# A change to a kernel

A Trainium2 kernel in raw Bass. Each change is traced through the code before it is run; then its result is given, and at the end why.

## The inputs

From the reference program:

~~~python
D_MODEL = 2048
BATCH = 1
SEQ = 256
DEPTH = 1
SSM_GROUP = 16
SSM_WIDTH = D_MODEL // 2
SSM_GROUPS = SSM_WIDTH // SSM_GROUP
SSM_STATE = 64
DT_MIN = 0.001
DT_MAX = 0.1
N_HEADS = 16
QK_NOPE = 128
QK_ROPE = 64
V_HEAD = 128
Q_LORA = 512
KV_LORA = 512
ROPE_THETA = 10000.0
BLOCK_Q = 128
N_BRANCHES = 2
GATE_WIDTH = N_BRANCHES * D_MODEL
IN_WIDTH = SSM_WIDTH + Q_LORA + KV_LORA + QK_ROPE + GATE_WIDTH
D_FF = -(-8 * D_MODEL // (3 * 256)) * 256
DEEPNORM_ALPHA = (2.0 * DEPTH) ** 0.25
DEEPNORM_BETA = (8.0 * DEPTH) ** -0.25
LN_EPS = 1e-5
RMS_EPS = 1e-6
kernel_name = "hybrid_s5_mla_gated_deepnorm"
~~~

The reference program's inputs, by name, type and shape:

~~~text
x: float32 [1, 256, 2048]
positions: int32 [1, 256]
w_in: float32 [1, 2048, 6208]
ssm_lambda_re: float32 [1, 64, 64]
ssm_lambda_im: float32 [1, 64, 64]
ssm_log_dt: float32 [1, 64]
ssm_b_re: float32 [1, 64, 64, 16]
ssm_b_im: float32 [1, 64, 64, 16]
ssm_c_re: float32 [1, 64, 16, 64]
ssm_c_im: float32 [1, 64, 16, 64]
ssm_d: float32 [1, 64, 16]
w_glu: float32 [1, 1024, 4096]
q_norm_g: float32 [1, 512]
w_uq: float32 [1, 512, 3072]
kv_norm_g: float32 [1, 512]
w_ukv: float32 [1, 512, 4096]
w_out: float32 [1, 2048, 2048]
ln1_g: float32 [1, 2048]
ln1_b: float32 [1, 2048]
w_ffn_gate: float32 [1, 2048, 5632]
w_ffn_up: float32 [1, 2048, 5632]
w_ffn_down: float32 [1, 5632, 2048]
ln2_g: float32 [1, 2048]
ln2_b: float32 [1, 2048]
~~~

## The kernel

This version passes the check below. Parts that the changes do not touch are left out, as marked.

~~~python
from contextlib import ExitStack
import numpy as np
import concourse.bass as bass
from concourse import mybir
P = 128
TOK = 256
D = 2048
SSM_W, LORA, ROPE, HEADS = 1024, 512, 64, 16
GROUP, STATE = 16, 64
D_FF = 5632
ALPHA = 2.0 ** 0.25
LN_EPS, RMS_EPS = 1e-5, 1e-6
SM_SCALE = 1.0 / (192.0 ** 0.5)
KT = D // P
FT = D_FF // P
UT = SSM_W // P
CT = LORA // P
SLAB = 8 * P
RING = 4
HG = HEADS // 4
PAIRS = SSM_W // (2 * GROUP)
FRONT0, FRONT_PER = 0, 4
FRONT_TURNS = 9
HEAD0 = FRONT0 + FRONT_PER * FRONT_TURNS
HEAD_PER, HEAD_HOLE = 24, 5
GLU0 = HEAD0 + HEAD_PER * HG
GLU_PER = 4
OUT0 = GLU0 + GLU_PER * 8
OUT_PER = 8
FFN0 = OUT0 + OUT_PER * 4
FFN_PER, FFN_TURNS = 8, FT // 2
DOWN0 = FFN0 + FFN_PER * FFN_TURNS
DOWN_PER, DOWN_REAL = 24, 22
HEAD_REAL = HEAD_PER - 1
D_HEAD0 = HEAD0
D_GLU0 = D_HEAD0 + HEAD_REAL * HG
D_OUT0 = D_GLU0 + 32
# ... lines 38 to 40 left out
C_ID, C_MASK, C_T, C_ONES, C_INVF, C_HALFPI, C_RMSEPS, C_LNEPS = 0, 128, 384, 640, 768, 769, 770, 771
C_N = 772
# ... lines 43 to 59 left out
class Steps:
# ... lines 61 to 65 left out
    def wait(self):
        self.eng.wait_ge(self.sem, self.base + self.n)
# ... lines 68 to 73 left out
def build(nc, slabs, x, pos, consts, cols, ssm, ssm_b, ssm_c, ln_rows, out):
    with ExitStack() as ctx:
        def sem(name):
            return ctx.enter_context(nc.semaphore(name))
# ... lines 78 to 84 left out
        cst = at("cst", o, [P, C_N]); o += 3104
        col = at("col", o, [P, P_N]); o += 192
        stats = at("stats", o, [P, 2, 4, 6]); o += 192
        moments = at("moments", o, [P, 2, 2]); o += 32
        rstd = at("rstd", o, [P, 2]); o += 32
# ... lines 90 to 93 left out
        rows = at("rows", a0, [P, 2, D])
        gb = at("gb", a0 + 16384, [P, 2, D])
        a1 = a0 + 32768
        cT = at("cT", a1, [P, 2 * CT, 2, TOK], F32R)
        cosT = at("cosT", a1 + 16384, [P, 4, TOK])
        sinT = at("sinT", a1 + 20480, [P, 4, TOK])
        prod = at("prod", a1 + 24576, [P, 4, 2 * TOK])
# ... lines 101 to 112 left out
        qT = at("qT", o, [P, 4, TOK])
        kT = at("kT", o + 4096, [P, 4, TOK]); o += 18432
# ... lines 115 to 126 left out
        sp = at("ssm_small", o, [P, 12, PAIRS]); o += 1536
# ... lines 128 to 135 left out
        squares = at("squares", a1 + 24576, [P, 8, TOK])
        rinv = at("rinv", a2, [P, 2, TOK])
        ps = ctx.enter_context(nc.psum_tensor("ps", [P, 8, 512], F32))
        GEMM, BU, YP, SC, PT, OP = 0, 2, 4, 5, 6, 7
# ... lines 140 to 142 left out
        hi_ready, lo_ready, slab_used = sem("hi_ready"), sem("lo_ready"), sem("slab_used")
        half_done, gemm_free = sem("half_done"), sem("gemm_free")
        in_x = [sem("in_x_left"), sem("in_x_right")]
        in_cst, in_small, in_rows, in_gb = sem("in_cst"), sem("in_small"), sem("in_rows"), sem("in_gb")
# ... lines 147 to 152 left out
        sq_ready, ss_psum, rms_root, c_ready, c_hi, c_lo = (sem(n) for n in (
            "sq_ready", "ss_psum", "rms_root", "c_ready", "c_hi", "c_lo"))
        slots_ready, phase_ready, trig_ready, bu_psum, rotated, states_ready, c_done = (
# ... lines 156 to 164 left out
        glu_tanh, mix_sum, mix_hi, mix_lo = (sem(n) for n in (
# ... lines 166 to 168 left out
        ffn_silu, ffn_prod, act_hi, act_lo, out_ready = (sem(n) for n in (
# ... lines 170 to 172 left out
        def _(sy):
            def load(v, at_dram, s):
                sy.wait_ge(lo_ready, v - (RING - 1))
                sy.dma_start(raw[:, s:s + 1, :], slabs[bass.ds(at_dram, 1)].rearrange("a p n -> p a n")
                             ).then_inc(raw_ready[s], 16)
            def skip(v, s):
                sy.wait_ge(lo_ready, v - (RING - 1))
                sy.sem_inc(raw_ready[s], 16)
            sy.dma_start(xrow[:, :, 0:D // 2], x.rearrange("(t p) d -> p t d", p=P)[:, :, 0:D // 2]).then_inc(in_x[0], 16)
            sy.dma_start(cst[:], consts).then_inc(in_cst, 16)
            sy.dma_start(raw[:, 0:1, :], slabs[0:1].rearrange("a p n -> p a n")).then_inc(raw_ready[0], 16)
            sy.dma_start(xrow[:, :, D // 2:], x.rearrange("(t p) d -> p t d", p=P)[:, :, D // 2:]).then_inc(in_x[1], 16)
# ... lines 185 to 187 left out
            sy.dma_start(col[:], cols).then_inc(in_small, 16)
            sy.dma_start(sp[:, 0:3, :], ssm).then_inc(in_small, 16)
            sy.dma_start(bpar[:], ssm_b).then_inc(in_small, 16)
            sy.dma_start(cP[:], ssm_c).then_inc(in_small, 16)
            sy.dma_start(posi[:], pos.to_broadcast([P, TOK])).then_inc(in_small, 16)
            with sy.Fori(1, FRONT_TURNS) as i:
                for k in range(FRONT_PER):
                    load(i * FRONT_PER + k, i * FRONT_PER + k, k)
            with sy.Fori(0, HG) as i:
                for k in range(HEAD_PER):
                    v = i * HEAD_PER + HEAD0 + k
                    if k == HEAD_HOLE:
# ... lines 200 to 212 stand in the diff
                for k in range(FFN_PER):
                    load(i * FFN_PER + FFN0 + k, i * FFN_PER + D_FFN0 + k, k % RING)
            sy.wait_ge(h_rows, 4)
            sy.dma_start(gb[:], ln_rows[1:2].rearrange("a b n -> a (b n)").to_broadcast([P, 2 * D])
                         .rearrange("p (b n) -> p b n", b=2)).then_inc(in_gb, 16)
            with sy.Fori(0, 4) as i:
                for k in range(DOWN_PER):
                    v = i * DOWN_PER + DOWN0 + k
# ... lines 221 to 225 left out
            for k in range(4):
                sy.wait_ge(out_ready, k + 1)
                t, h = k // 2, k % 2
                sy.dma_start(out_v[:, t, h * 1024:(h + 1) * 1024],
                             rows[:, t, h * 1024:(h + 1) * 1024]).then_inc(out_stored, 16)
            sy.wait_ge(out_stored, 64)
        def low_part(eng, unit, v, s, empty_after=0):
            eng.wait_ge(hi_ready, v + 1)
            unit.tensor_tensor(wlo[:, s, :], raw[:, s, :], whi[:, s, :].bitcast(F32), ALU.subtract
                               ).then_inc(lo_ready, 1 + empty_after)
        @block.gpsimd
        def _(po):
            nc.gpsimd.memset(bpad[:], 0.0).then_inc(b_padded, 1)
            nc.gpsimd.memset(cslot[:], 0.0).then_inc(b_padded, 1)
            with po.Fori(0, FRONT_TURNS) as i:
                for k in range(FRONT_PER):
                    low_part(po, nc.gpsimd, i * FRONT_PER + FRONT0 + k, k)
            with po.Fori(0, HG) as i:
                for k in range(HEAD_PER):
                    if k != HEAD_HOLE:
                        low_part(po, nc.gpsimd, i * HEAD_PER + HEAD0 + k, k % RING, int(k + 1 == HEAD_HOLE))
# ... lines 247 to 253 stand in the diff
                po.wait_ge(h_rows, 2 * t + 1)
                nc.gpsimd.tensor_tensor(rows[:, t, :], rows[:, t, :], gb[:, 1, :], ALU.add).then_inc(h_rows, 1)
        @block.scalar
        def _(ac):
            st = Steps(ac, act_step)
            def high(i, start, per, k, hole=()):
                if k % per in hole:
                    return
                s = (start + k) % RING
                v = i * per + (start + k)
                if isinstance(i, int) and i == 0 and start + k < RING:
                    ac.wait_ge(raw_ready[s], 16)
                else:
                    ac.wait_ge(raw_ready[s], i * (16 * per // RING) + 16 * ((start + k) // RING + 1))
                    ac.wait_ge(slab_used, v - (RING - 1))
                empty = 0
                while (k + 1 + empty) % per in hole:
                    empty += 1
                nc.scalar.activation(whi[:, s, :], raw[:, s, :], ACT.Copy).then_inc(hi_ready, 1 + empty)
            for k in range(8):
                ac.wait_ge(xt_psum, k + 1)
                nc.scalar.activation(xT[:, 2 * k:2 * k + 2, 0, :],
                                     ps[:, 2 + k % 6, :].rearrange("p (a t) -> p a t", a=2), ACT.Copy).then_inc(xt_hi, 1)
                if k < RING:
                    high(0, 0, FRONT_PER, k)
# ... lines 279 to 306 stand in the diff
                                     bias=cst[:, C_RMSEPS:C_RMSEPS + 1]).then_inc(rms_root, 1)
# ... lines 308 to 315 stand in the diff
            with ac.Fori(0, HG) as i:
                def hp(k):
                    high(i, HEAD0, HEAD_PER, k, (HEAD_HOLE,))
                ac.wait_ge(y_free, i * 2 + 1)
                nc.scalar.activation(bslot[:], bT[:, bass.ds(i * 2, 2)], ACT.Copy).then_inc(slots_ready, 1)
                for g in range(2):
                    nc.scalar.activation(cslot[g * 64:(g + 1) * 64, :, :, g * GROUP:(g + 1) * GROUP],
                                         cP[g * 64:(g + 1) * 64, bass.ds(i * 8, 8)], ACT.Copy).then_inc(slots_ready, 1)
                nc.scalar.activation(uslot[:], zT[:, bass.ds(i * 2 + 10, 2), :], ACT.Copy).then_inc(slots_ready, 1)
                def trig(n):
                    ac.wait_ge(phase_ready, i * 2 + n + 1)
                    nc.scalar.activation(sinT[:], cosT[:], ACT.Sin, scale=TWO_PI).then_inc(trig_ready, 1)
                    ac.wait_ge(trig_ready, i * 6 + 3 * n + 1)
                    nc.scalar.activation(cosT[:], cosT[:], ACT.Abs).then_inc(trig_ready, 1)
                    ac.wait_ge(trig_ready, i * 6 + 3 * n + 2)
                    nc.scalar.activation(cosT[:], cosT[:], ACT.Sin, scale=-TWO_PI,
                                         bias=cst[:, C_HALFPI:C_HALFPI + 1]).then_inc(trig_ready, 1)
                def exps(h):
                    ac.wait_ge(max_ready, i * 4 + h + 1)
                    nc.scalar.activation(prob[:, 0:P], prob[:, 0:P], ACT.Exp, bias=sm[:, 2:3], scale=SM_SCALE,
                                         accum_out=sm[:, 4:5]).then_inc(exp_done, 1)
                    nc.scalar.activation(prob[:, P:384], prob[:, P:384], ACT.Exp, bias=sm[:, 3:4], scale=SM_SCALE,
                                         accum_out=sm[:, 5:6]).then_inc(exp_done, 1)
                def tanh_gate(g):
                    ac.wait_ge(gemm_free, i * 20 + 18 + 12 + g + 1)
                    to = mla[:, bass.ds(i * 4 + g, 1), :] if g < 4 else gate[:, bass.ds(i * 4 + g - 4, 1), :]
                    nc.scalar.activation(to, gsum[:, g % 2:g % 2 + 1, :], ACT.Tanh, scale=0.5).then_inc(gate_done, 1)
                def copy_pt(h):
                    ac.wait_ge(pt_psum, i * 4 + h + 1)
                    nc.scalar.activation(probT[:], ps[:, PT, 0:384], ACT.Copy).then_inc(pt_copied, 1)
                hp(4)
                trig(0)
# ... lines 348 to 357 stand in the diff
                        copy_pt(g)
            for m in range(UT):
                ac.wait_ge(y_free, m + 2)
                nc.scalar.activation(zT[:, 10 + m, :], zT[:, 10 + m, :], ACT.Gelu_apprx_tanh).then_inc(y_act, 1)
            for m in range(UT):
                ac.wait_ge(y_act, m + 1)
                nc.scalar.activation(yT[:, m, 0, :], zT[:, 10 + m, :], ACT.Copy).then_inc(y_hi, 1)
            with ac.Fori(0, 8) as i:
                for e in range(2):
                    high(i, GLU0, GLU_PER, 2 * e + RING)
                    high(i, GLU0, GLU_PER, 2 * e + 1 + RING)
                    ac.wait_ge(gemm_free, i * 4 + 98 + 2 * e + 2)
                    nc.scalar.activation(tmpB[:, 1, :], tmpB[:, 1, :], ACT.Tanh, scale=0.5).then_inc(glu_tanh, 1)
                    ac.wait_ge(mix_sum, i * 2 + e + 1)
                    nc.scalar.activation(mixT[:, bass.ds(i * 2 + e, 1), 0, :], tmpB[:, 4:5, :], ACT.Copy,
                                         scale=0.5).then_inc(mix_hi, 1)
# ... lines 374 to 376 left out
            ac.wait_ge(var_ready, 1)
            nc.scalar.activation(rstd[:], moments[:, :, 1], ACT.Sqrt, bias=cst[:, C_LNEPS:C_LNEPS + 1]).then_inc(root_ready, 1)
            for k in range(KT):
                ac.wait_ge(h_f32, k + 1)
                nc.scalar.activation(hT[:, k, 0, :], tmp[:, k % 4, :], ACT.Copy).then_inc(h_hi, 1)
            with ac.Fori(0, FFN_TURNS) as i:
                for e in range(2):
                    high(i, FFN0, FFN_PER, 4 * e + RING)
                    high(i, FFN0, FFN_PER, 4 * e + 1 + RING)
                    ac.wait_ge(gemm_free, i * 4 + 138 + 2 * e + 1)
# ... lines 387 to 389 left out
                    ac.wait_ge(ffn_prod, i * 2 + e + 1)
                    nc.scalar.activation(act[:, bass.ds(i * 2 + e, 1), 0, :], tmp[:, 3:4, :], ACT.Copy).then_inc(act_hi, 1)
# ... lines 392 to 397 left out
            ac.wait_ge(var_ready, 2)
            nc.scalar.activation(rstd[:], moments[:, :, 1], ACT.Sqrt, bias=cst[:, C_LNEPS:C_LNEPS + 1]).then_inc(root_ready, 1)
        @block.tensor
        def _(pe):
            mm = nc.tensor.matmul
# ... lines 403 to 435 left out
            def front_turn(i, first):
                for e in range(2):
                    bank_free(i * 2 + e)
                    for h in range(2):
                        v = i * 4 + 2 * e + h
                        weights_in(v)
                        if first and e == 0:
                            pe.wait_ge(xt_lo, 4 * h + 4)
# ... lines 444 to 450 stand in the diff
                    pe.wait_ge(sq_ready, CT * n + m + 1)
                    ins = mm(ps[:, SC, n * TOK:(n + 1) * TOK], cst[:, C_ONES:C_ONES + P], squares[:, CT * n + m, :],
                             start=(m == 0), stop=(m == CT - 1), skip_group_check=True)
                ins.then_inc(ss_psum, 1)
            pe.wait_ge(b_padded, 6)
            for c in range(2):
                for q in range(2):
                    for n in range(4):
                        ins = nc.tensor.transpose(ps[:, 2 + q, n * P:(n + 1) * P],
                                                  bpad[:, c, (4 * q + n) * P:(4 * q + n + 1) * P], ident)
# ... lines 461 to 467 stand in the diff
                def latent_tiles(k, m, n_tiles, src0, extra=0):
                    weights_in(v0 + k)
                    for b in range(n_tiles):
                        bank_free(m0 + m + b)
                        ins = feature_tile((m + b) % 2, k % RING, CT * b, cT, range(src0, src0 + CT), True, True, None)
                        if b < n_tiles - 1:
                            ins.then_inc(half_done, 1)
                    ins.then_inc(slab_used, 1 + extra)
                def b_product(b):
                    if b == 0:
                        pe.wait_ge(slots_ready, i * 4 + 4)
                    pe.wait_ge(rotated, i * 4 + b + 1)
                    for e in range(2):
                        q = 2 * (b % 2) + e
                        for c in range(2):
                            ins = mm(ps[:, BU + e, c * TOK:(c + 1) * TOK], bslot[32 * q:32 * q + 32, b // 2, c, :],
                                     uslot[32 * q:32 * q + 32, b // 2, :], start=True, stop=True)
                    ins.then_inc(bu_psum, 1)
                def c_product(b):
                    pe.wait_ge(states_ready, i * 4 + b + 1)
# ... lines 488 to 494 left out
                    ins.then_inc(c_done, 1)
                def score(h):
# ... lines 497 to 501 left out
                    for q, (c0, n) in enumerate(((0, P), (P, 2 * P))):
                        o_ = ps[:, SC, c0:c0 + n]
# ... lines 504 to 507 left out
                def turn_probs(h):
# ... lines 509 to 511 left out
                    nc.tensor.transpose(ps[:, PT, 2 * P:3 * P], prob[:, 2 * P:3 * P], ident).then_inc(pt_psum, 1)
# ... lines 513 to 520 left out
                def gate_tile(g):
                    bank_free(m0 + 12 + g)
                    for h in range(2):
                        k = 8 + 2 * g + h
                        weights_in(v0 + k)
                        ins = feature_tile(g % 2, k % RING, 0, xT, range(8 * h, 8 * h + 8), h == 0, h == 1, None)
                        ins.then_inc(slab_used, 1)
# ... lines 528 to 534 left out
                for h in range(2):
# ... lines 536 to 542 left out
                    ins.then_inc(slab_used, 1)
# ... lines 544 to 549 left out
                gate_tile(1)
                values(0)
                turn_probs(1)
                score(2)
                gate_tile(2)
# ... lines 555 to 571 stand in the diff
                for e in range(4):
                    bank_free(i * 4 + (98 + e))
                    weights_in(i * GLU_PER + (GLU0 + e))
                    for kt in range(UT):
                        if isinstance(i, int) and e == 0:
                            pe.wait_ge(y_lo, kt + 1)
                        ins = feature_tile(e % 2, e, kt, yT, (kt,), kt == 0, kt == UT - 1, None)
                    ins.then_inc(slab_used, 1)
# ... lines 580 to 588 stand in the diff
                            bank_free(i * 2 + 130 + t)
                        ins = row_tile(t, k % RING, t, mixT, (2 * k, 2 * k + 1), k == 0, k == OUT_PER - 1)
# ... lines 591 to 596 stand in the diff
                    if k >= 6 and t == 0:
                        pe.wait_ge(h_f32, 2 * (k - 6) + 2)
                    for a in range(2):
                        ins = nc.tensor.transpose(ps[:, 2 + k % 6, a * TOK + t * P:a * TOK + (t + 1) * P],
                                                  rows[:, t, (2 * k + a) * P:(2 * k + a + 1) * P], ident)
                ins.then_inc(h_psum, 1)
            def ffn_turn(i, first):
                for e in range(4):
                    bank_free(i * 4 + 138 + e)
                    for h in range(2):
# ... lines 607 to 613 left out
                        ins.then_inc(slab_used, 1)
# ... lines 615 to 618 left out
            with pe.Fori(0, 4) as i:
                for k in range(DOWN_REAL):
# ... lines 621 to 627 left out
                    ins.then_inc(slab_used, 1 + (DOWN_PER - DOWN_REAL) * (k == DOWN_REAL - 1))
        @block.vector
        def _(ve):
            st = Steps(ve, dve_step)
            V = nc.vector
            def tile_sum(out_, bank, slab=None, half=None):
                if slab is not None:
                    ve.wait_ge(slab_used, slab + 1)
                else:
                    ve.wait_ge(half_done, half + 1)
                V.tensor_reduce(out_, ps[:, bank, :].rearrange("p (a t) -> p t a", a=2), mybir.AxisListType.X, ALU.add
                                ).then_inc(gemm_free, 1)
# ... lines 640 to 648 left out
            st(V.tensor_tensor(w[0], im, dt, ALU.mult)); st.wait()
            st(V.tensor_scalar(w[0], w[0], INV_2PI, None, ALU.mult)); st.wait()
            st(V.tensor_scalar(w[1], w[0], MAGIC, None, ALU.add)); st.wait()
            st(V.tensor_scalar(w[1], w[1], MAGIC, None, ALU.subtract)); st.wait()
            V.tensor_tensor(theta, w[0], w[1], ALU.subtract).then_inc(ssm_phase, 1)
            st(V.tensor_tensor(w[2], re, re, ALU.mult))
            st(V.tensor_tensor(w[3], im, im, ALU.mult)); st.wait()
            st(V.tensor_tensor(w[2], w[2], w[3], ALU.add)); st.wait()
# ... lines 657 to 659 left out
            st(V.tensor_tensor(sn, mag, sn, ALU.mult)); st.wait()
            st(V.tensor_scalar(cs, cs, -1.0, None, ALU.add)); st.wait()
            st(V.tensor_tensor(w[0], cs, re, ALU.mult))
            st(V.tensor_tensor(w[1], sn, im, ALU.mult)); st.wait()
            st(V.tensor_tensor(w[0], w[0], w[1], ALU.add))
            st(V.tensor_tensor(w[4], sn, re, ALU.mult))
            st(V.tensor_tensor(w[3], cs, im, ALU.mult)); st.wait()
            st(V.tensor_tensor(w[1], w[4], w[3], ALU.subtract))
            st(V.tensor_tensor(w[0], w[0], w[2], ALU.mult)); st.wait()
            st(V.tensor_tensor(w[1], w[1], w[2], ALU.mult)); st.wait()
# ... lines 670 to 675 left out
            st(V.tensor_tensor(pr[3], bpar[:, 0], wide(w[1]), ALU.mult)); st.wait()
            ve.wait_ge(b_padded, 2)
            for g in range(2):
                half = slice(64 * g, 64 * g + 64)
                for c, (one, two, op) in enumerate(((0, 1, ALU.subtract), (2, 3, ALU.add))):
                    V.tensor_tensor(bpad[half, c].rearrange("p (a b) -> p a b", a=PAIRS)[:, :, g * GROUP:(g + 1) * GROUP],
                                    pr[one][half], pr[two][half], op).then_inc(b_padded, 1)
            st(V.tensor_scalar(cP[:, :, 1, :], cP[:, :, 1, :], -1.0, None, ALU.mult))
            st(V.tensor_copy(ang[:, 0, :], posi[:])); st.wait()
            st(V.tensor_scalar(ang[:, 0, :], ang[:, 0, :], cst[:, C_INVF:C_INVF + 1], None, ALU.mult)); st.wait()
            st(V.tensor_scalar(ang[:, 1, :], ang[:, 0, :], INV_2PI, MAGIC, ALU.mult, ALU.add)); st.wait()
            st(V.tensor_scalar(ang[:, 1, :], ang[:, 1, :], MAGIC, None, ALU.subtract)); st.wait()
# ... lines 688 to 694 stand in the diff
            def rotate(t1, t2, out1, out2, signal, before=None):
                a, b, c, d = (prod[:, n, 0:TOK] for n in range(4))
                st(V.tensor_tensor(a, t1, cosr, ALU.mult))
                st(V.tensor_tensor(b, t2, sinr, ALU.mult))
                st(V.tensor_tensor(c, t1, sinr, ALU.mult))
                st(V.tensor_tensor(d, t2, cosr, ALU.mult)); st.wait()
                st(V.tensor_tensor(out1, a, b, ALU.subtract))
                ins = V.tensor_tensor(out2, c, d, ALU.add)
# ... lines 703 to 709 left out
            for n in range(2):
                ve.wait_ge(rms_root, n + 1)
                st(V.reciprocal(rinv[:, n, :], rinv[:, n, :])); st.wait()
                for m in range(CT * n, CT * n + CT):
                    V.scalar_tensor_tensor(zT[:, m, :], zT[:, m, :], col[:, P_CG + m:P_CG + m + 1], rinv[:, n, :],
                                           ALU.mult, ALU.mult).then_inc(c_ready, 1)
            for m in range(8):
                ve.wait_ge(c_hi, m + 1)
# ... lines 718 to 724 stand in the diff
                V.memset(start[:, n:n + 1], 0.0).then_inc(s_, 1)
            with ve.Fori(0, HG) as i:
                st.enter(i, DVE_HEAD_STEPS)
                v0, m0 = i * HEAD_PER + HEAD0, i * 20 + 18
                xR, xI = scan[:, 0], scan[:, 1]
                sR, sI = states[:, 0], states[:, 1]
                def phases(n):
                    for e in range(4):
                        th = sp[:, 4, bass.ds(i * 8 + (4 * n + e), 1)]
                        st(V.tensor_scalar(sinT[:, e, :], tvals, th, MAGIC, ALU.mult, ALU.add))
                    st.wait()
                    st(V.tensor_scalar(sinT[:], sinT[:], MAGIC, None, ALU.subtract)); st.wait()
                    for e in range(4):
# ... lines 738 to 780 stand in the diff
                                                 uslot[:, n, :], col[:, bass.ds(i * 2 + (P_D + n), 1)],
                                                 ps[:, YP, 0:TOK], ALU.mult, ALU.add)
                    ins.then_inc(y_free, 1)
                def softmax_max(h):
                    ve.wait_ge(scores, i * 4 + h + 1)
                    V.memset(start[:, 4:5], 0.0)
                    st(V.tensor_tensor_reduce(prob[:, 0:P], ps[:, SC, 0:P], cst[:, C_MASK + P:C_MASK + 2 * P], 1.0,
                                              NEG, ALU.add, ALU.max, sm[:, 0:1]))
                    st(V.tensor_tensor_reduce(prob[:, P:384], ps[:, SC, P:384], cst[:, C_MASK:C_MASK + 2 * P], 1.0,
                                              NEG, ALU.add, ALU.max, sm[:, 1:2])); st.wait()
                    V.tensor_scalar(sm[:, 2:4], sm[:, 0:2], -SM_SCALE, None, ALU.mult).then_inc(max_ready, 1)
                def normalise(h):
                    ve.wait_ge(exp_done, i * 8 + 2 * h + 2)
                    st(V.reciprocal(sm[:, 4:6], sm[:, 4:6])); st.wait()
                    st(V.tensor_scalar(prob[:, 0:P], prob[:, 0:P], sm[:, 4:5], None, ALU.mult))
                    V.tensor_scalar(prob[:, P:384], prob[:, P:384], sm[:, 5:6], None, ALU.mult).then_inc(prob_ready, 1)
                def gate_sum(g):
                    if g >= 2:
                        ve.wait_ge(gate_done, i * 8 + g - 1)
                    tile_sum(gsum[:, g % 2, :], g % 2, v0 + 9 + 2 * g)
                def head_out(h):
                    ve.wait_ge(o_psum, i * 4 + h + 1)
# ... lines 803 to 814 stand in the diff
                ve.wait_ge(gemm_free, m0 + 10)
                rotate(prod[:, 0, TOK:], prod[:, 1, TOK:], qr[:, 0, :], qr[:, 1, :], qk_ready)
                ve.wait_ge(half_done, i * 6 + 6)
                V.tensor_copy(vT[:, 0, :], ps[:, 0, :]).then_inc(gemm_free, 1)
# ... lines 819 to 851 stand in the diff
            for m in range(UT):
                ve.wait_ge(y_hi, m + 1)
                V.tensor_tensor(yT[:, m, 1, :], zT[:, 10 + m, :], yT[:, m, 0, :].bitcast(F32), ALU.subtract).then_inc(y_lo, 1)
            with ve.Fori(0, 8) as i:
                st.enter(i, DVE_GLU_STEPS)
                for e in range(2):
# ... lines 858 to 862 left out
                    st(V.scalar_tensor_tensor(tmpB[:, 2, :], tmpB[:, 1, :], 1.0, tmpB[:, 0, :], ALU.add, ALU.mult)); st.wait()
                    st(V.scalar_tensor_tensor(tmpB[:, 3:4, :], gate[:, bass.ds(kt, 1), :], 1.0, tmpB[:, 2:3, :],
                                              ALU.add, ALU.mult)); st.wait()
# ... lines 866 to 871 left out
                    ins.then_inc(mix_lo, 1)
                    ve.wait_ge(mix_lo, kt + 1)
            st.leave(8, DVE_GLU_STEPS)
            def residual_panel(i, m, half0, v_last):
                for t in range(2):
                    if t == 0:
                        ve.wait_ge(half_done, i + half0 + 1)
                    else:
                        ve.wait_ge(slab_used, v_last + 1)
                    r_ = rows[:, t, bass.ds(i * 512, 512)]
                    ins = V.scalar_tensor_tensor(r_, r_, ALPHA, ps[:, t, :], ALU.mult, ALU.add)
                    ins.then_inc(gemm_free, 1)
                    ve.wait_ge(gemm_free, m + t + 1)
                    st(V.bn_stats(stats[:, t, bass.ds(i, 1), :].rearrange("p a b -> p (a b)"), r_))
            def statistics():
                st.wait()
# ... lines 888 to 902 stand in the diff
            st(V.reciprocal(rstd[:], rstd[:])); st.wait()
            for t in range(2):
                V.tensor_scalar(rows[:, t, :], rows[:, t, :], moments[:, t, 0:1], rstd[:, t:t + 1], ALU.subtract,
                                ALU.mult).then_inc(normed, 1)
            def h_low(k):
                ve.wait_ge(h_hi, k + 1)
                V.tensor_tensor(hT[:, k, 1, :], tmp[:, k % 4, :], hT[:, k, 0, :].bitcast(F32), ALU.subtract).then_inc(h_lo, 1)
# ... lines 910 to 921 left out
            with ve.Fori(0, FFN_TURNS) as i:
                for e in range(2):
# ... lines 924 to 937 left out
                    ins = V.tensor_tensor(act[:, bass.ds(n, 1), 1, :], tmp[:, 3:4, :],
                                          act[:, bass.ds(n, 1), 0, :].bitcast(F32), ALU.subtract)
                    ins.then_inc(act_lo, 1)
                    ve.wait_ge(act_lo, n + 1)
            ve.wait_ge(h_rows, 4)
# ... lines 943 to 951 stand in the diff
                down_turn(i, False)
            st.leave(3, DVE_DOWN_STEPS)
            down_turn(3, True)
# ... lines 955 to 967 stand in the diff
    if k >= SLAB:
        return t.reshape(m // P, P, k // SLAB, SLAB).transpose(0, 2, 1, 3).reshape(-1, P, SLAB)
    n = SLAB // k
    return t.reshape(m // P // n, n, P, k).transpose(0, 2, 1, 3).reshape(-1, P, SLAB)
def blocks_for_rows(w):
    return w.reshape(-1, 2, P, 512).transpose(0, 2, 1, 3).reshape(-1, P, SLAB)
def pack_slabs(w_in, w_uq, w_ukv, w_glu, w_out, w_gate, w_up, w_down):
# ... lines 975 to 978 left out
    half = ROPE // 2
# ... lines 980 to 1047 left out
~~~

## The check

Each version is built for the chip and then run in the instruction-level simulator with its race detector on. The run must end, and the outputs must be finite and agree with the reference within bounds. A version can fail by a data race, a semaphore race, a deadlock, NaN or inf, wrong values, a read of memory that it has not written, or a refusal by the build. The simulator fills memory that was never written with NaN and refuses most reads of bytes that still belong to an earlier tile.

## Change 1, to the kernel above

~~~diff
--- before.py
+++ after.py
@@ -200,13 +200,20 @@
                         skip(v, k % RING)
                     else:
                         load(v, i * HEAD_REAL + D_HEAD0 + k - (k > HEAD_HOLE), k % RING)
-            sy.wait_ge(slab_used, GLU0)
-            sy.dma_start(rows[:], x.rearrange("(t p) d -> p t d", p=P)).then_inc(in_rows, 16)
-            sy.dma_start(gb[:], ln_rows[0:1].rearrange("a b n -> a (b n)").to_broadcast([P, 2 * D])
-                         .rearrange("p (b n) -> p b n", b=2)).then_inc(in_gb, 16)
-            with sy.Fori(0, (FFN0 - GLU0) // 4) as i:
+            with sy.Fori(0, 4) as i:
                 for k in range(4):
                     load(i * 4 + GLU0 + k, i * 4 + D_GLU0 + k, k)
+                sy.wait_ge(slab_used, GLU0)
+                sy.dma_start(rows[:, :, bass.ds(i * 512, 512)],
+                             x.rearrange("(t p) d -> p t d", p=P)[:, :, bass.ds(i * 512, 512)]).then_inc(in_rows, 16)
+            with sy.Fori(0, 4) as i:
+                for k in range(4):
+                    load(i * 4 + (GLU0 + 16) + k, i * 4 + (D_GLU0 + 16) + k, k)
+                sy.dma_start(gb[:, :, bass.ds(i * 512, 512)],
+                             ln_rows[0:1, :, bass.ds(i * 512, 512)].to_broadcast([P, 2, 512])).then_inc(in_gb, 16)
+            with sy.Fori(0, 8) as i:
+                for k in range(4):
+                    load(i * 4 + OUT0 + k, i * 4 + D_OUT0 + k, k)
             for k in range(FFN_PER):
                 load(FFN0 + k, D_FFN0 + k, k % RING)
             with sy.Fori(1, FFN_TURNS) as i:
@@ -247,7 +254,7 @@
             with po.Fori(0, 8) as i:
                 for k in range(GLU_PER):
                     low_part(po, nc.gpsimd, i * GLU_PER + GLU0 + k, k)
-            po.wait_ge(in_gb, 16)
+            po.wait_ge(in_gb, 64)
             for t in range(2):
                 po.wait_ge(h_psum, 8)
                 nc.gpsimd.tensor_tensor(rows[:, t, :], rows[:, t, :], gb[:, 0, :], ALU.mult).then_inc(h_rows, 1)
@@ -279,28 +286,32 @@
             ac.wait_ge(in_small, 80)
             ac.wait_ge(in_cst, 16)
             nc.scalar.activation(sp[:, 2, :], sp[:, 2, :], ACT.Exp).then_inc(ssm_exp, 1)
+            high(0, FRONT0, FRONT_PER, RING)
             ac.wait_ge(ssm_phase, 1)
             nc.scalar.activation(sp[:, 3, :], sp[:, 3, :], ACT.Exp).then_inc(ssm_exp, 1)
+            high(0, FRONT0, FRONT_PER, RING + 1)
             ac.wait_ge(ssm_phase, 2)
             nc.scalar.activation(sp[:, 5, :], sp[:, 4, :], ACT.Sin, scale=TWO_PI).then_inc(ssm_trig, 1)
             st(nc.scalar.activation(sp[:, 6, :], sp[:, 4, :], ACT.Abs))
             st.wait()
             nc.scalar.activation(sp[:, 6, :], sp[:, 6, :], ACT.Sin, scale=-TWO_PI,
                                  bias=cst[:, C_HALFPI:C_HALFPI + 1]).then_inc(ssm_trig, 1)
+            high(0, FRONT0, FRONT_PER, RING + 2)
+            high(0, FRONT0, FRONT_PER, RING + 3)
             ac.wait_ge(rope_phase, 1)
             nc.scalar.activation(ropecs[:, 1, :], ang[:, 0, :], ACT.Sin).then_inc(rope_trig, 1)
             st(nc.scalar.activation(ropecs[:, 0, :], ang[:, 0, :], ACT.Abs))
             st.wait()
             nc.scalar.activation(ropecs[:, 0, :], ropecs[:, 0, :], ACT.Sin, scale=-1.0,
                                  bias=cst[:, C_HALFPI:C_HALFPI + 1]).then_inc(rope_trig, 1)
-            with ac.Fori(0, 5) as i:
+            with ac.Fori(1, 5) as i:
                 for k in range(FRONT_PER):
                     high(i, FRONT0, FRONT_PER, k + RING)
             for m in range(8):
                 ac.wait_ge(gemm_free, m + 1)
                 nc.scalar.activation(squares[:, m, :], zT[:, m, :], ACT.Square).then_inc(sq_ready, 1)
-            high(5, FRONT0, FRONT_PER, RING)
-            high(5, FRONT0, FRONT_PER, RING + 1)
+            for k in range(FRONT_PER):
+                high(5, FRONT0, FRONT_PER, k + RING)
             for n in range(2):
                 ac.wait_ge(ss_psum, n + 1)
                 nc.scalar.activation(rinv[:, n, :], ps[:, SC, n * TOK:(n + 1) * TOK], ACT.Sqrt, scale=1.0 / LORA,
@@ -308,8 +319,6 @@
             for m in range(8):
                 ac.wait_ge(c_ready, m + 1)
                 nc.scalar.activation(cT[:, m, 0, :], zT[:, m, :], ACT.Copy).then_inc(c_hi, 1)
-            high(5, FRONT0, FRONT_PER, RING + 2)
-            high(5, FRONT0, FRONT_PER, RING + 3)
             with ac.Fori(6, FRONT_TURNS) as i:
                 for k in range(FRONT_PER):
                     high(i, FRONT0, FRONT_PER, k + RING)
@@ -348,10 +357,10 @@
                 for k in range(6, 12):
                     hp(k)
                 for g in range(8):
+                    if g < 4:
+                        exps(g)
                     if g == 3:
                         trig(1)
-                    if g < 4:
-                        exps(g)
                     hp(12 + 2 * g), hp(13 + 2 * g)
                     tanh_gate(g)
                     if g < 4:
@@ -444,7 +453,7 @@
                         ins = feature_tile(e, 2 * e + h, 0, xT, range(8 * h, 8 * h + 8), h == 0, h == 1, None)
                         ins.then_inc(slab_used, 1)
             front_turn(0, True)
-            with pe.Fori(1, 5) as i:
+            with pe.Fori(1, 6) as i:
                 front_turn(i, False)
             for n in range(2):
                 for m in range(CT):
@@ -461,7 +470,7 @@
                     ins.then_inc(bt_psum, 1)
                 if c == 0:
                     pe.wait_ge(bt_copied, 2)
-            with pe.Fori(5, FRONT_TURNS) as i:
+            with pe.Fori(6, FRONT_TURNS) as i:
                 front_turn(i, False)
             with pe.Fori(0, HG) as i:
                 v0, m0 = i * HEAD_PER + HEAD0, i * 20 + 18
@@ -555,17 +564,17 @@
                 values(1)
                 turn_probs(2)
                 score(3)
+                gate_tile(3)
                 c_product(1)
-                b_product(2)
-                gate_tile(3)
                 values(2)
                 turn_probs(3)
+                b_product(2)
                 gate_tile(4)
                 values(3)
                 b_product(3)
                 gate_tile(5)
+                gate_tile(6)
                 c_product(2)
-                gate_tile(6)
                 gate_tile(7)
                 c_product(3)
             def glu_turn(i):
@@ -580,9 +589,10 @@
             glu_turn(0)
             with pe.Fori(1, 8) as i:
                 glu_turn(i)
-            pe.wait_ge(mix_lo, KT)
-            with pe.Fori(0, 4) as i:
+            def out_turn(i, first):
                 for k in range(OUT_PER):
+                    if first:
+                        pe.wait_ge(mix_lo, 2 * k + 2)
                     weights_in(i * OUT_PER + OUT0 + k)
                     for t in range(2):
                         if k == 0:
@@ -591,6 +601,9 @@
                         if k == OUT_PER - 1 and t == 0:
                             ins.then_inc(half_done, 1)
                     ins.then_inc(slab_used, 1)
+            out_turn(0, True)
+            with pe.Fori(1, 4) as i:
+                out_turn(i, False)
             for k in range(8):
                 for t in range(2):
                     pe.wait_ge(normed, t + 1)
@@ -688,7 +701,7 @@
             for part in (PI_A, PI_B, PI_C):
                 st(V.scalar_tensor_tensor(ang[:, 0, :], ang[:, 1, :], -part, ang[:, 0, :], ALU.mult, ALU.add)); st.wait()
             V.tensor_scalar(ang[:, 0, :], ang[:, 0, :], 3.1415925, -3.1415925, ALU.min, ALU.max).then_inc(rope_phase, 1)
-            with ve.Fori(0, 5) as i:
+            with ve.Fori(0, 6) as i:
                 for e in range(2):
                     tile_sum(zT[:, bass.ds(i * 2 + e, 1), :].rearrange("p a t -> p (a t)"), e, i * 4 + 2 * e + 1)
             cosr, sinr = ropecs[:, 0, :], ropecs[:, 1, :]
@@ -718,7 +731,7 @@
                 V.tensor_tensor(cT[:, m, 1, :], zT[:, m, :], cT[:, m, 0, :].bitcast(F32), ALU.subtract).then_inc(c_lo, 1)
             ve.wait_ge(rope_trig, 2)
             rotate(zT[:, 8, :], zT[:, 9, :], zT[:, 8, :], zT[:, 9, :], None)
-            with ve.Fori(5, FRONT_TURNS) as i:
+            with ve.Fori(6, FRONT_TURNS) as i:
                 for e in range(2):
                     tile_sum(zT[:, bass.ds(i * 2 + e, 1), :].rearrange("p a t -> p (a t)"), e, i * 4 + 2 * e + 1)
             for n, s_ in enumerate((c_done, rotated, o_read, y_free)):
@@ -738,43 +751,47 @@
                         th = sp[:, 4, bass.ds(i * 8 + (4 * n + e), 1)]
                         ins = V.scalar_tensor_tensor(cosT[:, e, :], tvals, th, sinT[:, e, :], ALU.mult, ALU.subtract)
                     ins.then_inc(phase_ready, 1)
-                def to_scan(b):
-                    if b % 2 == 0:
-                        ve.wait_ge(trig_ready, i * 6 + 3 * (b // 2) + 3)
+                def trig_of(b):
+                    return cosT[:, 2 * (b % 2):2 * (b % 2) + 2, :], sinT[:, 2 * (b % 2):2 * (b % 2) + 2, :]
+                def of_pairs(a):
+                    return a.rearrange("p (a t) -> p a t", a=2)
+                def turn_back(b, half):
+                    c_, s_ = trig_of(b)
+                    uR, uI = ps[:, BU:BU + 2, 0:TOK], ps[:, BU:BU + 2, TOK:512]
+                    if half == 0:
+                        if b % 2 == 0:
+                            ve.wait_ge(trig_ready, i * 6 + 3 * (b // 2) + 3)
+                        else:
+                            ve.wait_ge(states_ready, i * 4 + b)
+                        ve.wait_ge(bu_psum, i * 4 + b + 1)
+                        st(V.tensor_tensor(of_pairs(prod[:, 0]), uR, c_, ALU.mult))
+                        st(V.tensor_tensor(of_pairs(prod[:, 1]), uI, s_, ALU.mult))
                     else:
-                        ve.wait_ge(states_ready, i * 4 + b)
-                    ve.wait_ge(bu_psum, i * 4 + b + 1)
-                    o_ = 2 * (b % 2)
-                    c_, s_ = cosT[:, o_:o_ + 2, :], sinT[:, o_:o_ + 2, :]
-                    uR, uI = ps[:, BU:BU + 2, 0:TOK], ps[:, BU:BU + 2, TOK:512]
-                    pr_ = [prod[:, n, :] for n in range(4)]
-                    wide_ = [p_.rearrange("p (a t) -> p a t", a=2) for p_ in pr_]
-                    st(V.tensor_tensor(wide_[0], uR, c_, ALU.mult))
-                    st(V.tensor_tensor(wide_[1], uI, s_, ALU.mult))
-                    st(V.tensor_tensor(wide_[2], uI, c_, ALU.mult))
-                    V.tensor_tensor(wide_[3], uR, s_, ALU.mult).then_inc(rotated, 1)
+                        st(V.tensor_tensor(of_pairs(prod[:, 2]), uI, c_, ALU.mult))
+                        V.tensor_tensor(of_pairs(prod[:, 3]), uR, s_, ALU.mult).then_inc(rotated, 1)
+                def combine(b):
                     ve.wait_ge(rotated, i * 4 + b + 2)
-                    st(V.tensor_tensor(pr_[0], pr_[0], pr_[1], ALU.add))
-                    st(V.tensor_tensor(pr_[2], pr_[2], pr_[3], ALU.subtract)); st.wait()
-                    for e in range(2):
-                        a_ = sp[:, 3, bass.ds(i * 8 + (2 * b + e), 1)].to_broadcast([P, TOK])
-                        cut = slice(e * TOK, (e + 1) * TOK)
-                        st(V.tensor_tensor_scan(xR[:, cut], a_, pr_[0][:, cut], 0.0, ALU.mult, ALU.add))
-                        st(V.tensor_tensor_scan(xI[:, cut], a_, pr_[2][:, cut], 0.0, ALU.mult, ALU.add))
-                def to_states(b):
-                    o_ = 2 * (b % 2)
-                    c_ = cosT[:, o_:o_ + 2, :].rearrange("p a t -> p (a t)")
-                    s_ = sinT[:, o_:o_ + 2, :].rearrange("p a t -> p (a t)")
-                    pr_ = [prod[:, n, :] for n in range(4)]
-                    st.wait()
-                    st(V.tensor_tensor(pr_[0], xR, c_, ALU.mult))
-                    st(V.tensor_tensor(pr_[1], xI, s_, ALU.mult))
-                    st(V.tensor_tensor(pr_[2], xI, c_, ALU.mult))
-                    st(V.tensor_tensor(pr_[3], xR, s_, ALU.mult)); st.wait()
-                    ve.wait_ge(c_done, i * 4 + b + 1)
-                    st(V.tensor_tensor(sR, pr_[0], pr_[1], ALU.subtract))
-                    ins = V.tensor_tensor(sI, pr_[2], pr_[3], ALU.add)
-                    ins.then_inc(states_ready, 1)
+                    st(V.tensor_tensor(prod[:, 0], prod[:, 0], prod[:, 1], ALU.add))
+                    st(V.tensor_tensor(prod[:, 2], prod[:, 2], prod[:, 3], ALU.subtract))
+                def recur(b, e):
+                    if e == 0:
+                        st.wait()
+                    a_ = sp[:, 3, bass.ds(i * 8 + (2 * b + e), 1)].to_broadcast([P, TOK])
+                    cut = slice(e * TOK, (e + 1) * TOK)
+                    st(V.tensor_tensor_scan(xR[:, cut], a_, prod[:, 0, cut], 0.0, ALU.mult, ALU.add))
+                    st(V.tensor_tensor_scan(xI[:, cut], a_, prod[:, 2, cut], 0.0, ALU.mult, ALU.add))
+                def turn_forward(b, half):
+                    c_, s_ = trig_of(b)
+                    if half == 0:
+                        st.wait()
+                        st(V.tensor_tensor(of_pairs(prod[:, 0]), of_pairs(xR), c_, ALU.mult))
+                        st(V.tensor_tensor(of_pairs(prod[:, 1]), of_pairs(xI), s_, ALU.mult))
+                        st(V.tensor_tensor(of_pairs(prod[:, 2]), of_pairs(xI), c_, ALU.mult))
+                    else:
+                        st(V.tensor_tensor(of_pairs(prod[:, 3]), of_pairs(xR), s_, ALU.mult)); st.wait()
+                        ve.wait_ge(c_done, i * 4 + b + 1)
+                        st(V.tensor_tensor(sR, prod[:, 0], prod[:, 1], ALU.subtract))
+                        V.tensor_tensor(sI, prod[:, 2], prod[:, 3], ALU.add).then_inc(states_ready, 1)
                 def y_tile(n):
                     ve.wait_ge(c_done, i * 4 + 2 * n + 3)
                     ins = V.scalar_tensor_tensor(zT[:, bass.ds(i * 2 + (10 + n), 1), :].rearrange("p a t -> p (a t)"),
@@ -803,12 +820,19 @@
                     ve.wait_ge(gate_done, i * 8 + h + 1)
                     g_ = mla[:, bass.ds(i * 4 + h, 1), :].rearrange("p a t -> p (a t)")
                     V.scalar_tensor_tensor(g_, g_, 1.0, ps[:, OP, 0:TOK], ALU.add, ALU.mult).then_inc(o_read, 1)
+                def latent_pair(k, to, h):
+                    tile_sum(to[:, h, :], 0, half=i * 6 + k + h // 2)
+                    tile_sum(to[:, h + 1, :], 1, slab=v0 + k + h // 2)
                 phases(0)
-                for k, to in ((0, qT), (2, kT)):
-                    for h in range(0, 4, 2):
-                        tile_sum(to[:, h, :], 0, half=i * 6 + k + h // 2)
-                        tile_sum(to[:, h + 1, :], 1, slab=v0 + k + h // 2)
-                to_scan(0)
+                latent_pair(0, qT, 0)
+                latent_pair(0, qT, 2)
+                latent_pair(2, kT, 0)
+                turn_back(0, 0)
+                latent_pair(2, kT, 2)
+                turn_back(0, 1)
+                combine(0)
+                recur(0, 0)
+                recur(0, 1)
                 st.wait()
                 tile_sum(prod[:, 0, TOK:], 0, half=i * 6 + 4)
                 tile_sum(prod[:, 1, TOK:], 1, slab=v0 + 4)
@@ -819,33 +843,49 @@
                 ve.wait_ge(slab_used, v0 + 8)
                 V.tensor_copy(vT[:, 1, :], ps[:, 1, :]).then_inc(gemm_free, 1)
                 softmax_max(0)
-                to_states(0)
+                turn_forward(0, 0)
                 normalise(0)
-                to_scan(1)
+                turn_forward(0, 1)
                 gate_sum(0)
                 softmax_max(1)
-                to_states(1)
+                turn_back(1, 0)
+                turn_back(1, 1)
                 normalise(1)
+                combine(1)
                 gate_sum(1)
+                recur(1, 0)
                 head_out(0)
                 softmax_max(2)
-                phases(1)
+                recur(1, 1)
                 normalise(2)
+                turn_forward(1, 0)
                 gate_sum(2)
+                turn_forward(1, 1)
                 head_out(1)
                 softmax_max(3)
+                phases(1)
+                normalise(3)
+                gate_sum(3)
                 y_tile(0)
-                normalise(3)
-                to_scan(2)
-                gate_sum(3)
                 head_out(2)
-                to_states(2)
+                turn_back(2, 0)
+                turn_back(2, 1)
+                combine(2)
                 gate_sum(4)
+                recur(2, 0)
+                recur(2, 1)
                 head_out(3)
-                to_scan(3)
+                turn_forward(2, 0)
                 gate_sum(5)
-                to_states(3)
+                turn_forward(2, 1)
+                turn_back(3, 0)
+                turn_back(3, 1)
                 gate_sum(6)
+                combine(3)
+                recur(3, 0)
+                recur(3, 1)
+                turn_forward(3, 0)
+                turn_forward(3, 1)
                 gate_sum(7)
                 y_tile(1)
             st.leave(HG, DVE_HEAD_STEPS)
@@ -888,15 +928,16 @@
                 for t in range(2):
                     ins = V.bn_aggr(moments[:, t, :], stats[:, t, :, :].rearrange("p a b -> p (a b)"))
                 ins.then_inc(var_ready, 1)
-            ve.wait_ge(in_rows, 16)
+            ve.wait_ge(in_rows, 64)
             ve.wait_ge(lo_ready, OUT0)
             for k in range(RING):
                 low_part(ve, V, OUT0 + k, k)
             with ve.Fori(0, 4) as i:
                 st.enter(i, DVE_OUT_STEPS)
-                for k in range(OUT_PER):
+                for k in range(OUT_PER - 1):
                     low_part(ve, V, i * OUT_PER + OUT0 + RING + k, k % RING)
                 residual_panel(i, i * 2 + 130, 6 * HG, i * OUT_PER + OUT0 + OUT_PER - 1)
+                low_part(ve, V, i * OUT_PER + OUT0 + RING + OUT_PER - 1, RING - 1)
             st.leave(4, DVE_OUT_STEPS)
             statistics()
             ve.wait_ge(root_ready, 1)
@@ -943,9 +984,12 @@
             def down_turn(i, last):
                 for k in range(DOWN_REAL - RING):
                     low_part(ve, V, i * DOWN_PER + DOWN0 + RING + k, k % RING, 2 * (k == DOWN_REAL - RING - 1))
+                if not last:
+                    for k in range(2):
+                        low_part(ve, V, i * DOWN_PER + DOWN0 + DOWN_PER + k, k)
                 residual_panel(i, i * 2 + (138 + 2 * FT), 6 * HG + 4, i * DOWN_PER + DOWN0 + DOWN_REAL - 1)
                 if not last:
-                    for k in range(RING):
+                    for k in range(2, RING):
                         low_part(ve, V, i * DOWN_PER + DOWN0 + DOWN_PER + k, k)
             with ve.Fori(0, 3) as i:
                 st.enter(i, DVE_DOWN_STEPS)
@@ -955,13 +999,12 @@
             statistics()
             ve.wait_ge(root_ready, 2)
             st(V.reciprocal(rstd[:], rstd[:])); st.wait()
-            ve.wait_ge(in_gb, 32)
+            ve.wait_ge(in_gb, 80)
             for t in range(2):
                 for h in range(2):
                     r_, cut = rows[:, t, h * 1024:(h + 1) * 1024], slice(h * 1024, (h + 1) * 1024)
-                    st(V.tensor_scalar(r_, r_, moments[:, t, 0:1], rstd[:, t:t + 1], ALU.subtract, ALU.mult)); st.wait()
-                    st(V.tensor_tensor(r_, r_, gb[:, 0, cut], ALU.mult)); st.wait()
-                    V.tensor_tensor(r_, r_, gb[:, 1, cut], ALU.add).then_inc(out_ready, 1)
+                    st(V.scalar_tensor_tensor(r_, r_, moments[:, t, 0:1], gb[:, 0, cut], ALU.subtract, ALU.mult)); st.wait()
+                    V.scalar_tensor_tensor(r_, r_, rstd[:, t:t + 1], gb[:, 1, cut], ALU.mult, ALU.add).then_inc(out_ready, 1)
 def blocks_for_features(w):
     k, m = w.shape
     t = w.reshape(k // P, P, m // P, P).transpose(2, 1, 0, 3).reshape(m // P, P, k)
~~~

### Trace

1. Hunks in order.
- Sync: the `rows` and `gb` loads become four 512-column DMAs each, placed among the GLU loads (`in_rows`, `in_gb`, `slab_used`).
- GpSimd: the `in_gb` wait goes from 16 to 64.
- Scalar: `high` for slabs 4..7 moves among the SSM activations. Slabs 26 and 27 move ahead of the `ss_psum` waits. `trig(1)` now follows `exps(3)`.
- Tensor: the front loop splits at 6. The head order changes. `out_turn` waits on `mix_lo` per k.
- Vector: the front loop splits at 6. `to_scan` and `to_states` are cut into pieces and interleaved (`prod`, `cosT`, `sinT`, bank BU). The `in_rows` wait becomes 64. `low_part` calls move around `residual_panel`. The `in_gb` wait becomes 80, and the final norm uses two ops.

2. Load indices. HEAD0 = 36, GLU0 = 132, OUT0 = 164, FFN0 = 196. The old loop covered 132..195. The new loops cover 132..147, 148..163 and 164..195, and `D_OUT0 = D_GLU0 + 32` keeps the DRAM index continuous. Ring slot k is unchanged.

3. Can `sy.wait_ge(slab_used, GLU0)` block? It follows loads 132..135. Load 135 waits for `lo_ready >= 132`, which GpSimd reaches with head slab 131. PE reaches `slab_used` 132 without any GLU slab. The `rows` DMAs sit behind the same wait as before, only later.

4. Semaphore counts. `in_rows` reaches 4×16 = 64, and Vector waits for 64. `in_gb` reaches 64 after the four pieces and 80 after the second load, which follows `h_rows >= 4`. The Trainium skill, DMA: Bandwidth & Descriptors, warns that DMAs sharing a semaphore fill each other's partial counts. Each wait here asks for the full total of the DMAs issued by then, so no partial count is relied on. The `gb` piece is [P, 2, 512] on both sides. It uses the same `to_broadcast` call with a unit leading dimension.

5. Do the later `gb` writes hit live bytes? `gb` spans a0+16384 to a1 and is written after the wait at 132, later than before. The tensors on lines 90 to 93 and 101 to 112 are left out, so further aliases cannot be listed.

6. Scalar prologue: can the new `high` calls deadlock? `high(0,0,4,4)` has v = 4 and waits `raw_ready[0] >= 32` and `slab_used >= 1`. Load 4 needs `lo_ready >= 1`, which follows high 0. PE slab 0 needs `xt_lo >= 4`. The Vector lines that raise `xt_lo` (640 to 648) are left out; they precede the first printed SSM op. Slabs 6 and 7 need `slab_used` 3 and 4, which are the first uses of bank 1. High 5 stands after the second Exp and highs 6 and 7 after both `ssm_trig` increments. Vector's SSM chain therefore gets its inputs before Scalar blocks on PE. `rope_phase` depends only on that chain. No cycle appears.

7. Front turn 5 now precedes the sum-of-squares matmuls. It needs slabs 20..23, made in Scalar's loop at i = 4. Its `bank_free(10)` and `bank_free(11)` are fed by Vector's loop, which now runs to i = 5. The squares wait `gemm_free >= 8`. Highs 24..27 need `slab_used` 21..24, all given by turn 5, and `lo_ready` comes from GpSimd. Scalar then reaches `ss_psum`. Tiles 10 and 11 of `zT` are separate from `squares`, which lies at a1+24576.

8. `st` counts per head turn. Old `to_scan` had 3+2+4 = 9 and new has 2+1+2+4 = 9. Old `to_states` had 5 and new has 3+2 = 5. `DVE_HEAD_STEPS` still holds.

9. Same-engine hazards on `prod`.
- `combine` waits `rotated >= 4i+b+2`, raised by the last product.
- `recur(b,0)` opens with `st.wait()`.
- `turn_forward(b,0)` waits for the scans before overwriting `prod[:,0]`.
- `turn_back(1,0)` and `turn_back(3,0)` wait `states_ready`.
- `turn_back(2,0)` waits `trig_ready >= 6i+6`, which follows `phase_ready` from `phases(1)`, issued after `turn_forward(1,1)`.
- `turn_back(b,1)` follows those waits in program order.
- The rope `tile_sum` into `prod[:,0,TOK:]` keeps its `st.wait()` after `recur(0,1)`.

10. Does `phases(1)` overwrite `sinT` while it is still read? The last reads are in `turn_forward(1,0)` and the first op of `turn_forward(1,1)`, which carries `st.wait()`. The write is ordered by that wait.

11. Can interleaving `turn_back(0,0)` between the kT pairs deadlock? It needs `bu_psum`, from `b_product(0)`, whose place in lines 528 to 549 is left out. PE can issue the second kT pair's first tile once `latent_pair(2,kT,0)` frees bank 0, and that precedes the wait. If `b_product(0)` follows both kT pairs, their banks are free in time. If it followed a later tile, the old order would also have blocked, because `to_scan(0)` preceded the rope sums there too.

12. Head order, PE against Vector and Scalar.
- `b_product(1)` must stand before `gate_tile(1)` or near it (544 to 549, left out). Vector's `turn_back(1,0)` now comes after `gate_sum(0)` and `softmax_max(1)`, later than before, so it asks less of PE.
- `score(2)` needs `normalise(1)`, `turn_probs(2)` needs `normalise(2)`, and both occur without later PE work.
- `gate_tile(3)` needs `gate_sum(1)` and slabs 14 and 15, made at Scalar g = 1.
- `c_product(1)` needs `turn_forward(1,1)`, which follows `gate_sum(2)`; that tile is already issued.
- Scalar at g = 3 runs `exps(3)` after `softmax_max(3)`, then `trig(1)` after `phases(1)`. `normalise(3)` needs only `exps(3)`.
- `gate_sum(3)` needs tanh 1. `y_tile(0)` needs `c_product(1)`. `head_out(2)` needs `values(2)` and tanh 2.
- `turn_back(2,0)` needs `b_product(2)`, after `turn_probs(3)`, which needs `normalise(3)` and copy 2.
- `b_product(3)` needs `turn_back(2,1)`. `head_out(3)` needs copy 3, after tanh 3, after `gate_sum(3)`.
- `gate_tile(6)` needs `gate_sum(4)`, and `c_product(2)` needs `turn_forward(2,1)`, after `gate_sum(5)`; PE has issued tile 5 by then.
- `turn_forward(3,1)` waits `c_done >= 4i+4`, which is `c_product(2)`.
Every chain points backwards in time.

13. Bank BU and the states. PE rewrites BU only after `rotated`, which is raised by the last reader. `sR` and `sI` are rewritten after `c_done`. Both guards are unchanged.

14. `out_turn(0)`: step k reads `mixT` tiles 2k and 2k+1 behind `mix_lo >= 2k+2`. Its weights' low parts come from Vector after the whole GLU loop, so it is ordered twice.

15. Moved `low_part` in OUT. At i = 0 Vector makes slabs 168..174, then waits for `slab_used >= 172`, which needs slabs only up to 171. Slab 175 follows into slot 3, which matches the old k = 7. The increment order is unchanged.

16. Down turn. The early slabs base+24 and base+25 use slots 0 and 1. Their highs need `slab_used >= base+21` and `base+22`, and PE reaches base+24 at k = 21 without the residual. Loads need `lo_ready >= base+21` and `base+22`, already base+24. Scalar's down lines are left out; the formula in `high` gives these values.

17. Final norm. ((r − mean)·g)·rstd + b equals the old expression up to rounding. Both inputs start at partition 0, and `st.wait()` separates the two ops. Two fewer `st` calls per piece come after the last loop.

18. Forecast. No printed line yields a fault. The riskiest new accesses are the split `rows` and `gb` DMAs, closed by `wait_ge(slab_used, GLU0)` and the full-count waits 64 and 80, and the `prod` reuse, closed by the waits in step 9. The version should pass.

Verdict before the run: it passes the check (chance of passing: 66 in 100).

### Result

The version failed with a data race.

~~~text
PsumBankConflict: PSUM bank conflict (core 0): Activation READ(ps) and the earlier PE WRITE(ps) both use PSUM bank 5, partitions 0-31, and nothing orders them: the earlier instruction is PE instruction #424 and engine Activation is only synchronized with PE instructions through #420.
Prior Instruction I-2196 :  PE Matmult wait:S[sq_ready]>=8 out=[dt.float32@ps_set+2816:[[4096, 128], [1, 256]]] in=[dt.float32@squares_97_set+1792:[[2048, 128], [1, 256]], dt.float32@cst_52_set+640:[[772, 128], [1, 128]]] start_tensor_calc=False stop_tensor_calc=True tile_size=(128, 128) tile_position=(0, 0)  update:S[ss_psum]++1
Current Instruction I-1168 : ACT Activation wait:S[ss_psum]>=1 out=[dt.float32@rinv_98_set:[[512, 128], [1, 256]]] in=[dt.float32@ps_set+2560:[[4096, 128], [1, 256]], dt.float32@cst_52_set+770:[[772, 128], [1, 1]], 0.001953125, 0] func=ActivationFunctionType.Sqrt  update:S[rms_root]++1
~~~

## Trying a fix

The message names two instructions in bank 5, which is `SC`. The PE write at offset 2816 = 5*512+256 is the n = 1, m = 3 sum-of-squares matmul (`sq_ready` >= 8, PE #424). The Activation read at 2560 is the n = 0 `Sqrt`, released by `ss_psum` >= 1, hence after #420 only. Different columns do not help: the Trainium skill, PSUM — Partial Sum Buffer, makes bank and quadrant the unit of conflict. Before the change PE ran slabs 20 onward after both sums, so `high(5, FRONT0, FRONT_PER, RING)`, waiting for `slab_used` >= 21, also ordered the first `Sqrt` behind #424. The hunk `with pe.Fori(1, 6) as i:` puts slabs 20..23 before the sums, and highs 24..27 now wait only for 21..24. A repair must order both reads after both sums; waiting for `ss_psum` 2 does so and keeps the new front order.

~~~diff
--- before.py
+++ after.py
@@ -314,5 +314,5 @@
                 high(5, FRONT0, FRONT_PER, k + RING)
             for n in range(2):
-                ac.wait_ge(ss_psum, n + 1)
+                ac.wait_ge(ss_psum, 2)
                 nc.scalar.activation(rinv[:, n, :], ps[:, SC, n * TOK:(n + 1) * TOK], ACT.Sqrt, scale=1.0 / LORA,
                                      bias=cst[:, C_RMSEPS:C_RMSEPS + 1]).then_inc(rms_root, 1)
~~~

With `ss_psum` at 2, PE has finished #424 before either `Sqrt` reads bank 5. PE needs only `sq_ready` 8 for that, and Scalar raises it earlier, so no cycle arises. `rms_root` still gets two increments and no other printed wait uses `ss_psum`. The remaining risk is a second fault that this one hid, in the reordered head loop or the split `rows` and `gb` loads, where left-out lines decide; the printed waits there appear sufficient. Chance of passing: 80 in 100.

The patched version passed the check.

The run passed and confirms the cause: both Sqrt reads now follow both sum groups. The patch cures the fault and keeps turn 5 where the change put it. It gives up one overlap, the first Sqrt beside the second group, which one shared bank does not allow anyway. The try's sentence that a repair "must order both reads after both sums" is too strict: PE could instead wait for `rms_root` >= 1 before the second group, or the two groups could use different banks. The patched version was not run on a chip, and no hunk of the change was tested alone.

## Why change 1 failed

The rule is from the Trainium skill, PSUM — Partial Sum Buffer: two engines must not use one bank × quadrant at once, even on disjoint columns. Before the change, turn 5 followed both groups and matmuls complete in program order, so the waits of highs 24 and 25 protected the Sqrt.

A chip could be harmed too (not run). Whether the first Sqrt meets group 1 depends on timing, since highs 24..27 run between the squares and the Sqrt. The page reports status 1004 and wrong reads.

The trace in hindsight. Step 7 stood on the fault: "Highs 24..27 need `slab_used` 21..24, all given by turn 5 … Scalar then reaches `ss_psum`." The numbers are right, but on these waits the step tested only for deadlock. It never asked what the `slab_used` waits had ordered before turn 5 moved, although the printed matmul and Sqrt both name `ps[:, SC, n * TOK:(n + 1) * TOK]`.

Step 18, "No printed line yields a fault", is therefore false. Step 17 miscounts: each piece had two `st` calls and now has one, so it is one fewer, not two. Step 6 is wrong that Vector's SSM chain "gets its inputs before Scalar blocks on PE": highs 4 and 5 wait for `slab_used` 1 and 2 before the `ssm_trig` increments, and high 4 waits even before the second Exp. No cycle follows, as the patched version ran to its end. Step 11's last sentence is wrong too: the old order summed both kT pairs before `to_scan(0)`, so the rope tiles' banks were free and a `b_product(0)` placed after those tiles would not have blocked there, while in the new order it would. None of these slips in steps 6, 11 and 17 has a bearing on the result. The trace named no second fault.

To carry over. When a block of PE work moves across other matmuls, list what every wait on that block's semaphore used to order through PE program order. Then check each PSUM access of another engine behind those waits by bank and 32-partition quadrant, not by columns.
